# A change to a kernel

A Trainium2 kernel in raw Bass. Each change is traced through the code before it is run; then its result is given, and at the end why.

## The inputs

From the reference program:

~~~python
D_MODEL = 2048
BATCH = 1
SEQ = 256
DEPTH = 1
DILATED_GROUPS = ((128, 1), (512, 4), (2048, 16))
N_ATTN_GROUPS = len(DILATED_GROUPS)
HEADS_PER_GROUP = 4
HEAD_DIM = 128
N_ATTN_HEADS = N_ATTN_GROUPS * HEADS_PER_GROUP
QKV_W = N_ATTN_HEADS * HEAD_DIM
ATTN_OUT = HEADS_PER_GROUP * HEAD_DIM
REL_BUCKETS = 32
REL_MAX_DIST = 2048
D_INNER = 2 * D_MODEL
SSM_HEAD_DIM = 64
SSM_HEADS = D_INNER // SSM_HEAD_DIM
SSM_GROUPS = 8
HEADS_PER_SSM_GROUP = SSM_HEADS // SSM_GROUPS
D_STATE = 128
CONV_K = 4
CHUNK = 128
CONV_DIM = D_INNER + 2 * SSM_GROUPS * D_STATE
D_FF = ((8 * D_MODEL // 3 + 255) // 256) * 256
SPLITS = (QKV_W, QKV_W, QKV_W, D_INNER, CONV_DIM, SSM_HEADS, D_MODEL, D_MODEL)
N_IN = sum(SPLITS)
EPS = 1e-6
BRANCH_WIDTH = D_MODEL // 2
N_BRANCH = 3
PLE_DIM = 256
NORM_EPS = 1e-6
LRU_BLOCK = 64
LRU_BLOCKS = BRANCH_WIDTH // LRU_BLOCK
CONV_WIDTH = 4
LRU_C = 8.0
NSA_HEADS = BRANCH_WIDTH // HEAD_DIM
NSA_KV_HEADS = 2
CMP_BLOCK = 32
CMP_STRIDE = 16
def setup_inputs(seed=0):
    out = dict(first_inputs(seed))
    for name, value in second_inputs(seed + 1).items():
        if name != "x":
            out[name + "_2"] = value
    return out
def setup_inputs(seed=0):
    import zlib
    import numpy as np
    out = dict(_drawn_inputs(seed))
    spreads = {}
    factors = {'b_mod': 3.621,
     'conv_b': 8.0,
     'd_skip': 4.404,
     'ssm_norm_w': 3.161,
     'conv_b_2': 2.744,
     'lru_ba_2': 52.161,
     'lru_bx_2': 22.084,
     'cmp_pos_2': 8.0,
     'nsa_q_gain_2': 8.0,
     'nsa_k_gain_2': 8.0,
     'fox_q_gain_2': 8.0,
     'fox_k_gain_2': 8.0}
    for name, (base, spread) in spreads.items():
        noise = np.random.default_rng([zlib.crc32(name.encode()), seed]).standard_normal(out[name].shape)
        drawn = base * np.exp(spread * noise) if base else spread * noise
        out[name] = jnp.asarray(drawn.astype(out[name].dtype))
    for name, factor in factors.items():
        out[name] = (out[name] * factor).astype(out[name].dtype)
    return out
~~~

## The kernel

This version passes the check below. Parts that the changes do not touch are left out, as marked.

~~~python
from contextlib import ExitStack
import numpy as np
import concourse.bass as bass
from concourse import mybir
F32 = mybir.dt.float32
F32R = mybir.dt.float32r
ALU = mybir.AluOpType
ACT = mybir.ActivationFunctionType
AX = mybir.AxisListType
P = 128
S = 256
D = 2048
DT = D // P
# ... lines 14 to 19 left out
PHASES = [
    ("qkv", 36, 36), ("dt", 1, 1), ("gs", 16, 16),
# ... lines 22 to 30 stand in the diff
_c = _e = 0
for _n, _k, _r in PHASES:
    C0[_n], E0[_n] = _c, _e
    _c, _e = _c + _k, _e + _r
CHUNKS = _c
KFO = 11
# ... lines 37 to 46 left out
for _n, _k in CST:
# ... lines 48 to 56 left out
def first_and_second_block(nc, w16, w11, wm, cst_d, onehot, xt, pt, wab, cw2, out):
    ctx = ExitStack()
    with ctx:
        BASE = 16512
        CSTB = BASE + 98304
        W = CSTB + 9216
        def sb(name, shape, offset, dt=F32):
            return nc.alloc_sbuf_tensor_at(name, shape, dt, offset=offset)
        def sem(name):
            return ctx.enter_context(nc.semaphore(name))
        raw = sb("raw", [P, 4, 16, P], BASE)
        wlo = sb("wlo", [P, 4, 16, P], BASE, F32R)
        whi = sb("whi", [P, 4, 16, P], BASE + 32768, F32R)
        act2 = sb("act2", [P, DT, 2, S], BASE + 65536, F32R)
        act_hi, act_lo = act2[:, :, 0, :], act2[:, :, 1, :]
# ... lines 72 to 87 left out
        rstd = sb("rstd", [P, S], CSTB + 8192)
        def C(name, a=0, n=1):
            return cst[:, CO[name] + a:CO[name] + a + n]
# ... lines 91 to 102 left out
        qkv = sb("qkv", [P, 36, S], W)
# ... lines 104 to 143 left out
        tf = sb("tf", [P, 4, S], W + 90112)
# ... lines 145 to 170 stand in the diff
        kp_lo = sb("kp_lo", [P, 2, 32, 30], R2 + 35840, F32R)
        cw2s = sb("cw2s", [P, 2, 2, P], R2 + 43520)
        hc = sb("hc", [P, 2, 2, 30], R2 + 45568)
        hct = sb("hct", [30, 2, 256], R2 + 20480)
# ... lines 175 to 182 stand in the diff
        fx = sb("fx", [P, 24, S], R2)
# ... lines 184 to 187 left out
        m2_hi, m2_lo = m2_2[:, :, 0, :], m2_2[:, :, 1, :]
# ... lines 189 to 192 left out
        accp = ctx.enter_context(nc.psum_tensor("accp", [P, 2, 512], F32))
# ... lines 194 to 199 stand in the diff
        raw_in = [sem(f"raw_in{i}") for i in range(4)]
        hi_done = sem("hi_done")
        lo_done = sem("lo_done")
        used = sem("used")
        evac = sem("evac")
        summed = sem("summed")
        shaped = sem("shaped")
# ... lines 207 to 212 left out
        quarter = sem("quarter")
        quarter_hi = sem("quarter_hi")
        quarter_lo = sem("quarter_lo")
# ... lines 216 to 220 left out
        rq, rm, rv, rs = sem("rms_squares"), sem("rms_sum"), sem("rms_recip"), sem("rms_root")
        acts_ok = sem("acts_ok")
# ... lines 223 to 237 left out
        y_mm, y_ev, sq_ok = sem("y_mm"), sem("y_ev"), sem("sq_ok")
# ... lines 239 to 245 stand in the diff
            "conv", "weights", "mm", "gates", "logs", "exps", "squares", "roots", "y"))
        lam_x = sem("lam")
        yb_ok = sem("yb_ok")
# ... lines 249 to 251 left out
        hn_ok = sem("head_normed")
# ... lines 253 to 259 stand in the diff
        YB = (3, 4, 0, 1)
        B2, _b = {}, 0
# ... lines 262 to 265 left out
        NSA_N = [0, 2, 4, 6, 12, 16]
# ... lines 267 to 282 stand in the diff
        MORDER = [0, 4, 1, 5, 2, 6, 3, 7] + list(range(8, 24))
        MSTAGES = [(0, 13, mraw_a, 4), (13, 16, mraw_b, 4), (16, 19, mraw_b, 4), (19, 20, mraw_w, 2), (20, 24, mraw_c, 2)]
        MACC = (macc, macp)
# ... lines 286 to 339 left out
        def _(pool):
            def lo_quarter(n, src):
                pool.wait_ge(quarter_hi, n + 1)
                t = slice(4 * (n % 4), 4 * (n % 4) + 4)
# ... lines 344 to 363 stand in the diff
                if wide:
                    both = x2.rearrange("p a n -> p (a n)")
                    if not last:
                        pe.matmul(acc, wh, both, start=first, stop=False, skip_group_check=True)
                    mm = pe.matmul(acc[:, 0:S], wl, x2[:, 0, :], start=False, stop=False, skip_group_check=True)
                    if last:
                        mm = pe.matmul(acc, wh, both, start=first, stop=True, skip_group_check=True)
                else:
                    pe.matmul(acc[:, 0:S], wh, x2[:, 0, :], start=first, stop=False)
                    pe.matmul(acc[:, 0:S], wh, x2[:, 1, :], start=False, stop=False)
                    mm = pe.matmul(acc[:, 0:S], wl, x2[:, 0, :], start=False, stop=last)
# ... lines 375 to 380 stand in the diff
# ... lines 381 to 393 left out
            def first_chunk(c, e, n):
                def rhs(k):
                    if k % 4 == 0:
                        pe.wait_ge(quarter_lo, 4 * n + k // 4 + 1)
                    return acts(k)
                chunk(c, e, rhs)
# ... lines 400 to 541 left out
            def late(rhs, k0, sm, n):
                def f(k):
                    if k == k0:
                        pe.wait_ge(sm, n)
                    return rhs(k)
                return f
# ... lines 548 to 590 left out
            def sixteen(ph, rhs=acts, first=None):
                def part(i):
                    for j in range(8):
                        chunk(C0[ph] + j + 8 * i, E0[ph] + j + 8 * i, first if first and i + j == 0 else rhs)
                part(0)
                for i in range(1, 2):
                    part(i)
            def halves(c, e, rhs, kts, ms=1):
                pe.wait_ge(lo_done, c + 1)
                for h in range(2):
                    n = 8 // kts // ms
                    for r in range(n):
                        eh = e + (h * n + r)
                        pe.wait_ge(*out_of(eh - 1))
                        for m in range(ms):
# ... lines 606 to 630 stand in the diff
# ... lines 631 to 634 left out
                for t in range(4):
                    for w in range(2):
                        mm = pe.matmul(pw[:, t, w * S:(w + 1) * S], wabs[:, t, w, :], uc[:, 4 * i + t, :], start=True, stop=True)
# ... lines 638 to 644 stand in the diff
# ... lines 645 to 648 left out
                src = hq_[:, n % 2, :] if cols == 512 else kcs[:, 0, :]
                pe.matmul(pw[:, 5, 0:cols], ones[:, :], src, start=True, stop=True).then_inc(hm, 1)
# ... lines 651 to 669 left out
            for j in range(8):
# ... lines 671 to 675 left out
                for h in range(2):
                    for k in range(4 * h, 4 * h + 4):
                        kk = 8 * (j % 4) + k
                        wh, wl = (w[:, c % 4, 2 * k:2 * k + 2, :].rearrange("p a n -> p (a n)") for w in (whi, wlo))
# ... lines 680 to 682 left out
                    mm.then_inc(used, 1)
            pe.wait_ge(*out_of(E0["cmp"] + 2))
# ... lines 685 to 691 stand in the diff
                pe.matmul(pw[:, 0, 0:30], cw2s[:, 0, m, :], hc[:, 0, m, :], start=m == 0, stop=m == 1)
            for x in range(2):
                for m in range(2):
# ... lines 695 to 701 stand in the diff
# ... lines 702 to 748 left out
            def attention(b0, b1, ph):
                att_logits(b0)
                for b in range(b0, b1):
# ... lines 752 to 767 stand in the diff
                if 2 <= c < 18 and c % 2 == 0:
                    head_sum(6 + c // 2)
# ... lines 770 to 780 stand in the diff
# ... lines 781 to 789 left out
        def _(act):
            def hi(c):
# ... lines 792 to 794 left out
                if c >= 4:
                    act.wait_ge(used, 2 * (c - 4) + 2)
                k = KFO if C0["fo"] <= c < C0["lx"] else 16
                act.activation(whi[:, c % 4, 0:k, :], raw[:, c % 4, 0:k, :], ACT.Copy).then_inc(hi_done, 1)
# ... lines 799 to 806 stand in the diff
# ... lines 807 to 809 left out
            act.activation(cact[:, :], C("c", 0, 16), ACT.Silu).then_inc(cact_ok, 1)
            act.wait_ge(x_in, 16)
            act.activation(sqT[:, :, :], xT[:, :, :], ACT.Square).then_inc(rq, 1)
# ... lines 813 to 932 left out
            def shape(e, buf, func, **kw):
                act.wait_ge(*out_of(e + 1))
                act.activation(buf, buf, func, **kw).then_inc(shaped, 1)
# ... lines 936 to 982 left out
            act.wait_ge(acts_ok, 4)
            act.wait_ge(used, 2 * C0["fo"])
            act.wait_ge(x1_st, 16)
            act.dma_start(x1r[:, :, :].rearrange("p k n -> p (k n)"), x1_d).then_inc(x1_in, 16)
            for i in range(0, 8):
                for m in range(2):
# ... lines 989 to 998 stand in the diff
                    for j in range(4):
                        c, e = C0[ph] + j + 4 * i, E0[ph] + j + 4 * i
# ... lines 1001 to 1012 stand in the diff
            for i in range(2):
                for j in range(4):
# ... lines 1015 to 1026 left out
                    if j == 0:
                        act.wait_ge(lru_mm, i + 1)
                        if not i:
                            act.dma_start(wabs[:, :, :, :], wab[:, 4:8]).then_inc(wab_in, 16)
                        for t in range(4):
# ... lines 1032 to 1039 stand in the diff
            split_hi(c + 2)
            act.wait_ge(spx, 2)
            act.activation(sft[32:40, 1, :], sft[32:40, 0, :], ACT.Exp, scale=-1.0).then_inc(spe, 1)
            act.wait_ge(*out_of(E0["bf"] + 1))
            act.activation(zf[0:24, :], zf[0:24, :], ACT.Sigmoid).then_inc(zf_ok, 1)
# ... lines 1045 to 1054 left out
            for c in range(20):
# ... lines 1056 to 1059 left out
                if c - 2 in NSA_N:
                    if c == 2:
                        act.wait_ge(gn_ok, 1)
                    act.wait_ge(*out_of(E0["nq"] + c))
# ... lines 1064 to 1066 left out
            for j in range(8):
                split_hi(C0["cmp"] + j + 1)
# ... lines 1069 to 1080 stand in the diff
                               pw[:, 2 + n % 2, :].rearrange("p (m t d) -> p m t d", m=2, t=2), ACT.Copy).then_inc(tp_ev, 1)
            act.wait_ge(kc_mm, 1)
            act.activation(kcT[:, :], pw[:, 0, 0:30], ACT.Copy)
            act.activation(kcs[:, 0, :], pw[:, 0, 0:30], ACT.Square).then_inc(hq, 1)
# ... lines 1085 to 1091 stand in the diff
                    kind, h0, q = BATCH[b]
                    n = P * (q + 1) if kind else 15
                    l = (lg3 if kind == 3 else lg2)[:, b % 2]
                    act.wait_ge(aA, 8 + b + 1)
                    for r in range(4):
# ... lines 1097 to 1104 stand in the diff
                    pt = (pT3 if kind == 3 else pT2)[:, b % 2].rearrange("p (r t) n -> p r t n", t=2)
                    rows, k = (P, q + 1) if kind else (15, 1)
# ... lines 1107 to 1117 stand in the diff
                if 3 <= c < 19 and c % 2:
                    head_root(7 + (c - 3) // 2, hr_[:, :], he_[:, :])
                if 2 <= c < 18 and c % 2 == 0:
                    act.wait_ge(*out_of(E0["fx"] + c))
                    head_squares(6 + c // 2, two(fx, c - 2))
                if c >= 19 and c % 2:
                    copy_out(8 + (c - 19) // 2, vn3[:, :, c - 19:c - 17, :])
# ... lines 1125 to 1134 stand in the diff
            for c in range(2):
                split_hi(C0["ple"] + c + 1)
                for h in range(2):
                    act.wait_ge(used, 2 * (C0["ple"] + c) + h + 1)
# ... lines 1139 to 1150 left out
        def _(dve):
# ... lines 1152 to 1158 left out
            def split_lo(c):
                lo(c + 1)
            def add(c, e, out):
                dve.wait_ge(used, 2 * c + 2)
                dve.tensor_reduce(out, accp[:, e % 2, :].rearrange("p (a n) -> p n a", a=2), AX.X, ALU.add).then_inc(summed, 1)
# ... lines 1164 to 1173 left out
            def pair(hi, lo, src):
                dve.tensor_copy(hi, src)
                dve.drain()
                return dve.tensor_tensor(lo, src, hi.bitcast(F32), ALU.subtract)
# ... lines 1178 to 1186 left out
            def newton(r, v, tmp):
                dve.tensor_tensor(tmp, r, r, ALU.mult)
                dve.drain()
                dve.tensor_tensor(tmp, tmp, v, ALU.mult)
                dve.drain()
                dve.tensor_scalar(tmp, tmp, -0.5, 1.5, ALU.mult, ALU.add)
                dve.drain()
                dve.tensor_tensor(r, r, tmp, ALU.mult)
                dve.drain()
# ... lines 1196 to 1262 left out
            def low_quarter(n, src):
                dve.wait_ge(quarter_hi, n + 1)
                t = slice(4 * (n % 4), 4 * (n % 4) + 4)
                dve.tensor_tensor(act_lo[:, t, :], src[:, t, :], act_hi[:, t, :].bitcast(F32), ALU.subtract).then_inc(quarter_lo, 1)
# ... lines 1267 to 1511 left out
            for i in range(0, 8):
                for m in range(2):
# ... lines 1514 to 1519 left out
                    fin = Cd("fin", i * 2 + m)
# ... lines 1521 to 1523 left out
                    dve.tensor_scalar(sqt, sqt, fin, None, ALU.mult)
# ... lines 1525 to 1556 stand in the diff
                ins = dve.memset(ub2[:, n, 0:3], 0.0)
# ... lines 1558 to 1570 left out
            for i in range(2):
# ... lines 1572 to 1593 left out
                for t in range(4):
                    dve.wait_ge(*out_of(E0["lg"] + 4 * i + t + 1))
                    dve.tensor_tensor(gl[:, t, :], gl[:, t, :], lt[:, t, :], ALU.mult)
                    dve.drain()
# ... lines 1598 to 1633 stand in the diff
            f = slice(32, 40)
# ... lines 1635 to 1666 left out
            for c in range(2, 20):
# ... lines 1668 to 1677 left out
                if c == 14:
# ... lines 1679 to 1686 stand in the diff
# ... lines 1687 to 1705 left out
            def att_scale(b):
# ... lines 1707 to 1723 left out
                for r in range(4):
                    ins = dve.tensor_scalar(l[:, r, :], l[:, r, :], r_[:, r:r + 1], None, ALU.mult)
                ins.then_inc(aB, 1)
            def att_moved(b):
# ... lines 1728 to 1730 left out
# ... lines 1731 to 1770 stand in the diff
# ... lines 1771 to 1798 left out
def tiles(w, kt=16):
    k, m = w.shape
    return w.reshape(k // P // kt, kt, P, m // P, P).transpose(3, 0, 2, 1, 4)
# ... lines 1802 to 1821 left out
def pack(a):
    f = lambda n: np.asarray(a[n])
    w_in = f("w_in")[0]
    chunks = [tiles(w_in[:, 0:4608])]
# ... lines 1826 to 1839 left out
    w2 = f("w_in_2")[0]
    b2 = f("b_in_2")[0]
    o2, at2 = {}, 0
    for name, n in (("lx", 1024), ("lg", 1024), ("q", 1024), ("kv", 1536), ("bg", 24), ("ng", 1024),
                    ("fx", 3072), ("ff", 8), ("fg", 1024), ("mg", 6144)):
        o2[name] = slice(at2, at2 + n)
        at2 += n
    mg = [slice(o2["mg"].start + 2048 * b, o2["mg"].start + 2048 * b + 2048) for b in range(3)]
    def gates(v):
        out = np.zeros(v.shape[:-1] + (P,), v.dtype)
        out[..., 0:24] = v[..., o2["bg"]]
        out[..., 32:40] = v[..., o2["ff"]]
        return out
# ... lines 1853 to 1863 stand in the diff
    w16 = np.concatenate([c.reshape(-1, P, 16, P) for c in chunks])
# ... lines 1865 to 1874 left out
    put("fin", per_tile(f("final_norm_w")))
# ... lines 1876 to 1885 left out
    put("b2", per_tile(np.concatenate(order)))
# ... lines 1887 to 1892 left out
    for name, src in (("gnq", "nsa_q_gain_2"), ("gnk", "nsa_k_gain_2"), ("gfq", "fox_q_gain_2"), ("gfk", "fox_k_gain_2")):
        put(name, f(src)[0][:, None])
    put("ln2", per_tile(f("ln_gain_2")[0]))
# ... lines 1896 to 1912 left out
def kernel(**inputs):
# ... lines 1914 to 1919 left out
    args = [nc.dram_tensor(k, arrays[k].shape, _mybir.dt.float32, kind="ExternalInput").ap() for k in _NAMES]
    args.append(nc.dram_tensor("out_dram", (P, DT * S), _mybir.dt.float32, kind="ExternalOutput").ap())
# ... lines 1922 to 1925 left out
~~~

## The check

Each version is built for the chip and then run in the instruction-level simulator with its race detector on. The run must end, and the outputs must be finite and agree with the reference within bounds. A version can fail by a data race, a semaphore race, a deadlock, NaN or inf, wrong values, a read of memory that it has not written, or a refusal by the build. The simulator fills memory that was never written with NaN and refuses most reads of bytes that still belong to an earlier tile.

## Change 1, to the kernel above

~~~diff
--- before.py
+++ after.py
@@ -22,9 +22,8 @@
     ("ssm0", 40, 40), ("sp0", 16, 16), ("ssm1", 40, 40), ("sp1", 16, 16),
     ("ap", 4, 8), ("ga", 16, 16), ("wo", 16, 16),
     ("fi", 88, 88), ("fo", 64, 16),
-    ("lx", 8, 8), ("lg", 8, 8), ("wba", 8, 16), ("mga", 16, 16),
-    ("bf", 1, 1), ("nq", 20, 20), ("cmp", 8, 2), ("ng", 8, 8), ("wbb", 8, 16), ("mgb", 16, 16),
-    ("fx", 24, 24), ("fg", 8, 8), ("wbc", 8, 16), ("mgc", 16, 16),
+    ("lx", 8, 8), ("lg", 8, 8), ("bf", 1, 1), ("nq", 20, 20), ("cmp", 8, 2), ("bra", 24, 32),
+    ("ng", 8, 8), ("fx", 24, 24), ("brb", 24, 32), ("fg", 8, 8), ("brc", 24, 32),
     ("w2", 16, 16), ("ple", 2, 8), ("pg", 16, 16),
 ]
 C0, E0 = {}, {}
@@ -145,26 +144,28 @@
         hf = sb("hf", [P, 2, S], W + 94208)
         x1r = sb("x1r", [P, DT, S], BASE + 81920)
         ssum = sb("ssum", [P, 2, S], W + 96256)
-        x2T = sb("x2T", [P, DT, S], W)
+        x2T = sb("x2T", [P, DT, S], W + 49152)
+        root3 = sb("root3", [P, S], W + 12288)
         accM = sb("accM", [P, DT, S], W + 16384)
-        sqF = sb("sqF", [P, DT, S], W + 49152)
+        sqF = sb("sqF", [P, DT, S], W + 65536)
         yb2 = sb("yb2", [P, 8, 2, S], W + 32768, F32R)
         yb_hi, yb_lo = yb2[:, :, 0, :], yb2[:, :, 1, :]
-        gate = sb("gate", [P, 8, S], W + 40960)
         R2 = W + 49152
-        proj = sb("proj", [P, DT, S], R2)
+        stat = sb("stat", [P, 6, S], R2)
         tm2 = sb("tm2", [P, 4, S], W + 98304)
         t3 = sb("t3", [P, 2, S], W + 102400)
-        uc = sb("uc", [P, 8, S], R2)
-        gl = sb("gl", [P, 4, S], R2 + 8192)
-        lr, li, lt, la, lw = (sb(n, [P, 4, S], R2 + 12288 + 4096 * k) for k, n in enumerate(("lr", "li", "lt", "la", "lw")))
-        wabs = sb("wabs", [P, 4, 2, P], R2 + 32768)
-        ub2 = sb("ub2", [P, 2, 259], R2 + 36864)
+        uc = sb("uc", [P, 8, S], R2 + 20480)
+        gl = sb("gl", [P, 4, S], R2 + 28672)
+        lw = sb("lw", [P, 4, S], R2 + 32768)
+        lr, li, lt = (sb(n, [P, 4, S], W + 4096 * k) for k, n in enumerate(("lr", "li", "lt")))
+        la = sb("la", [P, 4, S], W + 98304)
+        wabs = sb("wabs", [P, 4, 2, P], R2 + 36864)
+        ub2 = sb("ub2", [P, 2, 259], R2 + 40960)
         lcon = sb("lcon", [P, 6, 8], CSTB + 7968)
         zf = sb("zf", [P, S], CSTB + 6272)
         gn = sb("gn", [P, 2, 24], CSTB + 7296)
         cn = sb("cn", [P, 2, 8], CSTB + 7488)
-        sft = sb("sft", [P, 5, S], W + 32768)
+        sft = sb("sft", [P, 5, S], W + 4096)
         nk = sb("nk", [P, 20, S], R2)
         kp = sb("kp", [P, 2, 32, 30], R2 + 20480)
         kp_hi = sb("kp_hi", [P, 2, 32, 30], R2 + 28160, F32R)
@@ -175,8 +176,8 @@
         vcn = sb("vcn", [15, 2, P], R2 + 46080)
         kcT = sb("kcT", [P, 30], R2 + 47104)
         kcs = sb("kcs", [P, 5, 30], R2 + 47232)
-        hq_ = sb("hsq", [P, 2, 512], W + 32768)
-        hr_, hv_, ht_, he_ = (sb(n, [P, 512], W + 36864 + 2048 * k) for k, n in enumerate(("hroot", "hval", "htmp", "hrec")))
+        hq_ = sb("hsq", [P, 2, 512], W)
+        hr_, hv_, ht_, he_ = (sb(n, [P, 512], W + 4096 + 2048 * k) for k, n in enumerate(("hroot", "hval", "htmp", "hrec")))
         lg2 = sb("lg2", [P, 2, 4, S], R2 + 20480)
         pT2 = sb("pT2", [P, 2, 8, P], R2 + 28672)
         vn2 = sb("vn2", [P, 2, 4, P], R2 + 36864)
@@ -194,6 +195,7 @@
         pw = ctx.enter_context(nc.psum_tensor("pw", [P, 6, 512], F32))
         x1_d = nc.dram_tensor("x1_d", [P, DT * S], F32, kind="Internal").ap()
         ac_d = nc.dram_tensor("ac_d", [SG, 8 * S], F32, kind="Internal").ap()
+        x1f_d = nc.dram_tensor("x1f_d", [P, DT * S], F32, kind="Internal").ap()
         gs_d = nc.dram_tensor("gs_d", [P, DT * S], F32, kind="Internal").ap()
         br_d = nc.dram_tensor("br_d", [4, 3 * 512], F32, kind="Internal").ap()
         bw_d = nc.dram_tensor("bw_d", [4, P, 3 * 512], F32, kind="Internal").ap()
@@ -239,7 +241,7 @@
         ssq_mm, ssq_v, ssq_r, grp = sem("ssq_mm"), sem("ssq_v"), sem("ssq_r"), sem("grp_done")
         gs_st, gs_in = sem("gs_st"), [sem("gs_in0"), sem("gs_in1")]
         x1_st, x1_in = sem("x1_st"), sem("x1_in")
-        mg_ok, hid_ok, m2_ok, mgb_ok, x1_ok, gs_used = (sem(n) for n in ("mg_ok", "hid_ok", "m2_ok", "mgb_ok", "x1_ok", "gs_used"))
+        mg_ok, hid_ok, m2_ok, x1_ok, gs_used, x1f_st = (sem(n) for n in ("mg_ok", "hid_ok", "m2_ok", "x1_ok", "gs_used", "x1f_st"))
         pad_ok = sem("pad_ok")
         out_ok, out_st = sem("out_ok"), sem("out_st")
         uc_ok, wab_in, lru_mm, lru_g, lru_l, lru_e, lru_w, lru_q, lru_y = (sem("lru_" + n) for n in (
@@ -253,7 +255,7 @@
         hct_mm, hct_ev = sem("hidden_turned"), sem("hidden_moved")
         p_ok, p_land, h_ok = sem("p_ok"), sem("p_land"), sem("h_ok")
         SH0, _p = {}, 0
-        for name, n in (("ga", 16), ("fi", 44), ("mga", 16), ("mgb", 16), ("mgc", 16), ("pg", 16)):
+        for name, n in (("ga", 16), ("fi", 44), ("pg", 16)):
             SH0[name] = _p
             _p += n
         NMOD1 = 8
@@ -267,16 +269,27 @@
         BATCH = [(kind, 4 * g, q) for g in range(2) for q in (1, 0) for kind in range(3)]
         BATCH += [(3, 4 * g, q) for g in range(2) for q in (1, 0)]
         NSA_B = 12
-        RIDES = {b: [b + 1] for b in range(1, 7)} | {NSA_B + b: [2 * b, 2 * b + 1] for b in range(4)}
+        RIDES = {b: [2 * b + 2, 2 * b + 3] for b in range(10)} | {10: [22], 11: [23]}
+        RIDES |= {NSA_B + b: [4 * b + n for n in range(4)] for b in range(4)}
         CLOSED = [n for n, b in enumerate(BATCH) if b[0] >= 2]
         UNITS = [(j, q) for j in range(4) for q in (1, 0)]
         GS = [[3 + 2 * u, 4 + 2 * u] if u < 5 else [8 + u] for u in range(8)]
-        SUMS = ("qkv", "dt", "sp0", "sp1", "ga", "wo", "fi", "fo", "wba", "mga", "wbb", "mgb", "wbc", "mgc", "w2", "pg")
-        FREED, _n = [], {True: 0, False: 0}
+        SUMS = ("qkv", "dt", "sp0", "sp1", "ga", "wo", "fi", "fo", "w2", "pg")
+        TRIPLES = ("lx",)
+        FREED, WIDE, REGION, SHARED, _n = [], [], [], [], {True: 0, False: 0}
         for name, _, r in PHASES:
-            for _ in range(r):
-                _n[name in SUMS] += 1
-                FREED.append((name in SUMS, _n[name in SUMS]))
+            for i in range(r):
+                by_dve = name in SUMS or name[:2] == "br" and i % 4 >= 2
+                _n[by_dve] += 1
+                triple = name in TRIPLES and i < 3
+                e = len(FREED)
+                REGION.append(((e + 1) % 2 if triple and i == 0 else E0[name] % 2 if triple else e % 2, 1 if triple and i == 2 else 0))
+                SHARED.append(1 if triple and i == 1 else 0)
+                WIDE.append(name in SUMS and not triple)
+                FREED.append((by_dve, _n[by_dve]))
+        def acc_of(e):
+            bank, half = REGION[e]
+            return accp[:, bank, :] if WIDE[e] else accp[:, bank, half * S:half * S + S]
         def out_of(n):
             by_dve, count = FREED[n - 1]
             return (summed if by_dve else evac), count
@@ -344,20 +357,17 @@
                 nc.gpsimd.tensor_tensor(act_lo[:, t, :], src[:, t, :], act_hi[:, t, :].bitcast(F32), ALU.subtract).then_inc(quarter_lo, 1)
             for m in range(4, 8):
                 lo_quarter(m, sq1)
-            for m in range(8, 12):
-                lo_quarter(m, accM)
         @block.tensor
         def _(pe):
             def chunk(c, e, rhs, nk=16, start=True, stop=True):
                 if start and e >= 2:
                     pe.wait_ge(*out_of(e - 1))
                 pe.wait_ge(lo_done, c + 1)
-                wide = FREED[e][0]
                 for k in range(nk):
                     x2 = rhs(k)
                     wh, wl = whi[:, c % 4, k, :], wlo[:, c % 4, k, :]
                     first, last = start and k == 0, stop and k == nk - 1
-                    mm = product(accp[:, e % 2, :], wh, wl, x2, first, last, wide)
+                    mm = product(acc_of(e), wh, wl, x2, first, last, WIDE[e])
                     if k == 7 or k == nk - 1:
                         mm.then_inc(used, 1)
             def product(acc, wh, wl, x2, first, last, wide):
@@ -375,6 +385,21 @@
                 return mm
             def acts(k):
                 return act2[:, k]
+            def triple(c, e, n):
+                pe.wait_ge(*out_of(e))
+                for q in range(4):
+                    pe.wait_ge(quarter_lo, 4 * n + q + 1)
+                    for i in range(3):
+                        if q == 0:
+                            pe.wait_ge(lo_done, c + i + 1)
+                        for k in range(4 * q, 4 * q + 4):
+                            wh, wl = whi[:, (c + i) % 4, k, :], wlo[:, (c + i) % 4, k, :]
+                            acc = acc_of(e + i)
+                            pe.matmul(acc, wh, act_hi[:, k, :], start=k == 0 and i < 2, stop=False, skip_group_check=True)
+                            pe.matmul(acc, wh, act_lo[:, k, :], start=False, stop=False, skip_group_check=True)
+                            mm = pe.matmul(acc, wl, act_hi[:, k, :], start=False, stop=k == 15, skip_group_check=True)
+                        if q == 3:
+                            mm.then_inc(used, 2)
             def mod_block(n):
                 pe.wait_ge(macc_ok, n + 1)
                 if n:
@@ -606,25 +631,25 @@
                             for k in range(kts):
                                 kk = 8 * h + (r * ms + m) * kts + k
                                 x2 = rhs(k)
-                                acc = accp[:, eh % 2, m * S:(m + 1) * S] if ms > 1 else accp[:, eh % 2, :]
-                                mm = product(acc, whi[:, c % 4, kk, :], wlo[:, c % 4, kk, :], x2, k == 0, k == kts - 1, ms == 1)
+                                acc = accp[:, eh % 2, m * S:(m + 1) * S]
+                                mm = product(acc, whi[:, c % 4, kk, :], wlo[:, c % 4, kk, :], x2, k == 0, k == kts - 1, False)
                     mm.then_inc(used, 1)
-            def branch(ph, n):
-                if n == 7:
-                    pe.wait_ge(acts_ok, n)
-                def half(i):
-                    for j in range(4):
-                        def rhs(k):
-                            if n > 7 and i + j == 0 and k % 4 == 0:
-                                pe.wait_ge(yb_ok, 2 * (n - 8) + k // 4 + 1)
-                            return yb2[:, k]
-                        halves(C0["wb" + ph] + j + 4 * i, E0["wb" + ph] + 2 * j + 8 * i, rhs, 8)
-                half(0)
-                for i in range(1, 2):
-                    half(i)
-                sixteen("mg" + ph)
-            first_chunk(C0["lx"], E0["lx"], 2)
-            for j in range(1, 8):
+            def branch_chunk(ph, n):
+                c, e = C0["br" + ph] + n, E0["br" + ph] + n // 3 * 4 + n % 3
+                if n % 3 < 2:
+                    chunk(c, e, acts)
+                    return
+                def rhs(k):
+                    if n == 2 and ph == "a" and k == 0:
+                        pe.wait_ge(acts_ok, 7)
+                    if n == 2 and ph == "b" and k == 0:
+                        pe.wait_ge(yb_ok, 8)
+                    if n == 2 and ph == "c":
+                        pe.wait_ge(yb_ok, 8 + k + 1)
+                    return yb2[:, k]
+                halves(c, e, rhs, 8)
+            triple(C0["lx"], E0["lx"], 2)
+            for j in range(3, 8):
                 chunk(C0["lx"] + j, E0["lx"] + j, acts)
             for i in range(2):
                 chunk(C0["lg"] + 4 * i, E0["lg"] + 4 * i, acts)
@@ -638,7 +663,6 @@
                 mm.then_inc(lru_mm, 1)
                 for j in range(1, 4):
                     chunk(C0["lg"] + 4 * i + j, E0["lg"] + 4 * i + j, acts)
-            branch("a", 7)
             chunk(C0["bf"], E0["bf"], acts)
             def head_sum(n, cols=512):
                 pe.wait_ge(hq, n + 1)
@@ -685,7 +709,7 @@
             for n in range(4):
                 mm = pe.transpose(pw[:, 4, 30 * n:30 * n + 30], hct[0:30, n // 2, n % 2 * P:n % 2 * P + P], ident[0:30, 0:30])
             mm.then_inc(hct_mm, 1)
-            chunk(C0["ng"], E0["ng"], acts)
+            branch_chunk("a", 0)
             pe.wait_ge(cw2_in, 16)
             pe.wait_ge(hct_ev, 1)
             for m in range(2):
@@ -695,7 +719,7 @@
                     mm = pe.matmul(pw[0:15, 1, x * P:(x + 1) * P], hc[:, 1, m, 15 * x:15 * x + 15], cw2s[:, 1, m, :], start=m == 0, stop=m == 1)
             mm.then_inc(kc_mm, 1)
             transposes([nk[:, n, :] for n in (14, 15, 18, 19)], 6)
-            chunk(C0["ng"] + 1, E0["ng"] + 1, acts)
+            branch_chunk("a", 1)
             head_sum(6, 30)
             def att_logits(b):
                 kind, h0, q = BATCH[b]
@@ -752,16 +776,16 @@
                     if b + 1 < b1:
                         att_logits(b + 1)
                     rides = RIDES.get(b, [])
-                    for c in rides[1:]:
-                        chunk(C0[ph] + c - 1, E0[ph] + c - 1, acts)
+                    for n in rides[:-1]:
+                        branch_chunk(ph, n)
                     if b > b0:
                         att_values(b - 1)
-                    for c in rides[-1:]:
-                        chunk(C0[ph] + c, E0[ph] + c, acts)
+                    branch_chunk(ph, rides[-1])
                     att_turn(b)
                 att_values(b1 - 1)
-            attention(0, NSA_B, "ng")
-            branch("b", 8)
+            attention(0, NSA_B, "a")
+            for c in range(8):
+                chunk(C0["ng"] + c, E0["ng"] + c, acts)
             for c in range(25):
                 if c < 24:
                     chunk(C0["fx"] + c, E0["fx"] + c, acts)
@@ -770,11 +794,16 @@
                 if c >= 18 and c % 2 == 0:
                     pe.wait_ge(*out_of(E0["fx"] + c))
                     transposes([fx[:, c - 2, :], fx[:, c - 1, :]], c // 2 - 1)
-            attention(NSA_B, len(BATCH), "fg")
-            branch("c", 9)
+            attention(NSA_B, len(BATCH), "b")
+            for n in range(16, 24):
+                branch_chunk("b", n)
+            for c in range(8):
+                chunk(C0["fg"] + c, E0["fg"] + c, acts)
+            for n in range(24):
+                branch_chunk("c", n)
             merged2 = lambda k: m2_2[:, k]
             pe.wait_ge(m2_ok, 1)
-            sixteen("w2", merged2, late(merged2, 15, acts_ok, 10))
+            sixteen("w2", merged2, late(merged2, 15, acts_ok, 8))
             pe.wait_ge(p_ok, 1)
             for c in range(2):
                 halves(C0["ple"] + c, E0["ple"] + 4 * c, lambda k: p2[:, k], 2, ms=2)
@@ -799,8 +828,9 @@
             def split_hi(c):
                 hi(c + 1)
             def take(c, e, out, func=ACT.Copy, n=S, rows=P, **kw):
-                act.wait_ge(used, 2 * c + 2)
-                act.activation(out, accp[0:rows, e % 2, 0:n], func, **kw).then_inc(evac, 1)
+                act.wait_ge(used, 2 * (c + SHARED[e]) + 2)
+                bank, half = REGION[e]
+                act.activation(out, accp[0:rows, bank, half * S:half * S + n], func, **kw).then_inc(evac, 1)
             def root(n, o, v):
                 act.wait_ge(rv, n)
                 act.activation(o, v, ACT.Sqrt).then_inc(rs, 1)
@@ -989,10 +1019,14 @@
                     for q in range(4):
                         c = C0["fo"] + 4 * m + q + 8 * i
                         split_hi(c + 1)
+            act.wait_ge(rq, 3)
+            act.dma_start(x1f_d, x1r[:, :, :].rearrange("p k n -> p (k n)")).then_inc(x1f_st, 16)
             warm_root()
-            root(3, sqF[:, 3, :], sqF[:, 0, :])
-            root(4, rstd[:, :], sqF[:, 4, :])
+            root(3, rstd[:, :], stat[:, 2, :])
+            root(4, root3[:, :], stat[:, 3, :])
             for n in range(8, 12):
+                if n == 10:
+                    act.wait_ge(x1f_st, 16)
                 hi_quarter(n, accM)
             def biased(ph, n, dst, func):
                 for i in range(0, n):
@@ -1001,12 +1035,26 @@
                         split_hi(c + 1)
                         act.wait_ge(post, max(1, j + 4 * i))
                         take(c, e, dst(i, j), func, bias=Cd("b2", i * 4 + (B2[ph] + j)))
-            def branch(ph):
-                for c in range(C0["wb" + ph], C0["mg" + ph]):
-                    split_hi(c + 1)
-                for j in range(16):
-                    split_hi(C0["mg" + ph] + j + 1)
-                    shape(E0["mg" + ph] + j, tm2[:, j % 4, :], ACT.Sigmoid, bias=C("b2", B2["mg" + ph] + j))
+            def branch_take(ph, n):
+                split_hi(C0["br" + ph] + n + 1)
+                if n % 3 < 2:
+                    m = n // 3 * 2 + n % 3
+                    if m >= 4:
+                        act.wait_ge(*out_of(E0["br" + ph] + (m - 4) // 2 * 4 + 2 + m % 2 + 1))
+                    elif m == 0 and ph == "a":
+                        act.wait_ge(acts_ok, 7)
+                    elif m == 0:
+                        act.wait_ge(yb_ok, 8 if ph == "b" else 16)
+                    take(C0["br" + ph] + n, E0["br" + ph] + n // 3 * 4 + n % 3, tm2[:, m % 4, :], ACT.Sigmoid,
+                         bias=C("b2", B2["mg" + ph] + m))
+            def gate_take(ph, t):
+                split_hi(C0[ph] + t + 1)
+                done = 8 if ph == "fg" else 0
+                if t == 0:
+                    act.wait_ge(*out_of(E0["brb" if ph == "fg" else "bra"] + 32))
+                if t >= 4:
+                    act.wait_ge(yb_ok, done + t - 3)
+                take(C0[ph] + t, E0[ph] + t, tm2[:, t % 4, :], ACT.Silu, bias=C("b2", B2[ph] + t))
             act.wait_ge(pad_ok, 1)
             act.dma_start(wabs[:, :, :, :], wab[:, 0:4]).then_inc(wab_in, 16)
             biased("lx", 2, lambda i, j: ub2[:, j % 2, 3:259], ACT.Identity)
@@ -1032,8 +1080,6 @@
                             act.activation(lr[:, t, :], pw[:, t, 0:S], ACT.Sigmoid, bias=C("ba", 4 * i + t))
                             ins = act.activation(li[:, t, :], pw[:, t, S:2 * S], ACT.Sigmoid, bias=C("bx", 4 * i + t))
                         ins.then_inc(lru_g, 1)
-            act.wait_ge(acts_ok, 7)
-            branch("a")
             c, e = C0["bf"], E0["bf"]
             split_hi(c + 1)
             take(c, e, zf[:, :], ACT.Identity, bias=C("b2", B2["bf"]))
@@ -1069,12 +1115,9 @@
                 if j % 4 == 3:
                     c, e = C0["cmp"] + j, E0["cmp"] + j // 4
                     take(c, e, hct[0:30, j // 4, :], ACT.Silu, n=256, rows=30)
-            def gate_of(ph, c):
-                split_hi(C0[ph] + c + 1)
-                take(C0[ph] + c, E0[ph] + c, gate[:, c, :], ACT.Silu, bias=C("b2", B2[ph] + c))
             act.wait_ge(hct_mm, 1)
             act.activation(hc[:, :, :, :].rearrange("p x m n -> p (x m n)"), pw[:, 4, 0:120], ACT.Copy).then_inc(hct_ev, 1)
-            gate_of("ng", 0)
+            branch_take("a", 0)
             def copy_out(n, dst):
                 act.wait_ge(tp_mm, n + 1)
                 act.activation(dst.rearrange("p t m d -> p m t d"),
@@ -1085,7 +1128,7 @@
             act.activation(vcn[:, :, :].rearrange("p a n -> p (a n)"), pw[0:15, 1, 0:256], ACT.Copy).then_inc(kc_ev, 1)
             for n in range(2):
                 copy_out(6 + n, vn2[:, :, 2 * n:2 * n + 2, :])
-            gate_of("ng", 1)
+            branch_take("a", 1)
             head_root(6, kcs[:, 1, :], kcs[:, 2, :])
             def attention(b0, b1, ph):
                 for b in range(b0, b1):
@@ -1097,8 +1140,8 @@
                         kw = {"accum_out": sums[:, b % 2, r:r + 1]} if kind else {}
                         ins = act.activation(l[:, r, 0:n], l[:, r, 0:n], ACT.Exp, bias=nmx[:, b % 2, r:r + 1], **kw)
                     ins.then_inc(aX, 1)
-                    for c in RIDES.get(b, []):
-                        gate_of(ph, c)
+                    for n in RIDES[b]:
+                        branch_take(ph, n)
                     act.wait_ge(aT, 8 + b + 1)
                     if b - b0 >= 2:
                         act.wait_ge(aO, 8 + b - 1)
@@ -1107,11 +1150,11 @@
                     act.activation(pt[0:rows, :, 0:k, :],
                                    pw[0:rows, 2:4, :].rearrange("p b (r t n) -> p (b r) t n", r=2, t=2)[:, :, 0:k, :],
                                    ACT.Copy).then_inc(aC, 1)
-            attention(0, NSA_B, "ng")
-            act.wait_ge(acts_ok, 8)
-            branch("b")
+            attention(0, NSA_B, "a")
+            for t in range(8):
+                gate_take("ng", t)
             split_hi(C0["fx"] + 1)
-            act.wait_ge(mgb_ok, 1)
+            act.wait_ge(yb_ok, 8)
             for c in range(25):
                 if 0 < c < 24:
                     split_hi(C0["fx"] + c + 1)
@@ -1125,10 +1168,16 @@
                 if c < 24:
                     take(C0["fx"] + c, E0["fx"] + c, fx[:, c, :], ACT.Identity, bias=C("b2", B2["fx"] + c))
             copy_out(11, vn3[:, :, 6:8, :])
-            attention(NSA_B, len(BATCH), "fg")
-            act.wait_ge(acts_ok, 9)
-            branch("c")
-            act.wait_ge(acts_ok, 10)
+            attention(NSA_B, len(BATCH), "b")
+            for n in range(16, 24):
+                branch_take("b", n)
+            for t in range(8):
+                gate_take("fg", t)
+            act.wait_ge(yb_ok, 16)
+            act.dma_start(x2T[:, :, :].rearrange("p k n -> p (k n)"), x1f_d).then_inc(x1_in, 16)
+            for n in range(24):
+                branch_take("c", n)
+            act.wait_ge(acts_ok, 8)
             act.dma_start(p_in[:, :, :], pt).then_inc(p_land, 16)
             for j in range(16):
                 split_hi(C0["w2"] + j + 1)
@@ -1525,32 +1574,29 @@
                     dve.drain()
                     dve.scalar_tensor_tensor(ssum[:, 1:2, :], sqt, fin, ssum[:, 1:2, :], ALU.mult, ALU.add)
             dve.drain().then_inc(rq, 1)
-            v3, rec3, tmp, root3, rec4, w, v4, both = (sqF[:, k, :] for k in (1, 0, 2, 3, 4, 5, 7, 8))
+            v3, w, rec, rec3, tmp = (stat[:, k, :] for k in range(5))
             dve.wait_ge(rm, 3)
             dve.tensor_scalar(v3, pw[:, 4, 0:S], 1.0 / D, EPS, ALU.mult, ALU.add)
-            dve.drain()
-            dve.reciprocal(rec3, v3).then_inc(rv, 1)
             dve.tensor_scalar(w, pw[:, 4, S:2 * S], 1.0 / D, None, ALU.mult)
-            dve.tensor_tensor(lcon[:, 0:2, :].rearrange("p a k -> p (a k)"), C("fin", 0, 16), C("ln2", 0, 16), ALU.mult)
             dve.drain()
             dve.scalar_tensor_tensor(w, v3, EPS, w, ALU.mult, ALU.add)
             dve.drain()
-            dve.reciprocal(rec4, w)
-            dve.drain()
-            dve.tensor_tensor(rec4, rec4, v3, ALU.mult).then_inc(rv, 1)
-            dve.tensor_tensor(v4, w, rec3, ALU.mult)
+            dve.reciprocal(rec, w).then_inc(rv, 1)
+            dve.reciprocal(rec3, v3).then_inc(rv, 1)
+            dve.tensor_tensor(lcon[:, 0:2, :].rearrange("p a k -> p (a k)"), C("fin", 0, 16), C("ln2", 0, 16), ALU.mult)
             dve.wait_ge(rs, 3)
-            newton(root3, v3, tmp)
+            newton(rstd[:, :], w, tmp)
+            def normed(m):
+                for k in range(4 * m, 4 * m + 4):
+                    ins = dve.scalar_tensor_tensor(accM[:, k, :], x1r[:, k, :], lcon[:, k // 8, k % 8:k % 8 + 1], rstd[:, :], ALU.mult, ALU.mult)
+                ins.then_inc(quarter, 1)
+            normed(0)
+            for m in range(1, 4):
+                normed(m)
+                low_quarter(7 + m, accM)
+            low_quarter(11, accM)
             dve.wait_ge(rs, 4)
-            newton(rstd[:, :], v4, tmp)
-            dve.tensor_tensor(both, root3, rstd[:, :], ALU.mult)
-            dve.drain()
-            for m in range(4):
-                for k in range(4 * m, 4 * m + 4):
-                    ins = dve.scalar_tensor_tensor(accM[:, k, :], x1r[:, k, :], lcon[:, k // 8, k % 8:k % 8 + 1], both, ALU.mult, ALU.mult)
-                for k in range(4 * m, 4 * m + 4):
-                    ins2 = dve.scalar_tensor_tensor(x2T[:, k, :], x1r[:, k, :], C("fin", k), root3, ALU.mult, ALU.mult)
-                ins2.then_inc(quarter, 1)
+            newton(root3[:, :], v3, tmp)
             for _ in range(2):
                 dve.drain().then_inc(acts_ok, 1)
             for n in range(2):
@@ -1598,36 +1644,24 @@
                     ins = pair(yb_hi[:, 4 * i + t, :], yb_lo[:, 4 * i + t, :], gl[:, t, :])
                 ins.then_inc(lru_y, 1)
             dve.drain().then_inc(acts_ok, 1)
-            def branch(ph):
-                for j in range(16):
-                    c, e = C0["wb" + ph] + j // 2, E0["wb" + ph] + j
-                    if j % 2 == 0:
-                        split_lo(c + 1)
-                    dve.wait_ge(used, 2 * c + j % 2 + 1)
-                    dve.tensor_reduce(proj[:, j, :], accp[:, e % 2, :].rearrange("p (a n) -> p n a", a=2), AX.X, ALU.add).then_inc(summed, 1)
-                def merge(m):
-                    o = accM[:, m, :] if ph == "a" else t3[:, m % 2, :]
-                    dve.wait_ge(shaped, SH0["mg" + ph] + m + 1)
-                    ins = dve.tensor_tensor(o, proj[:, m, :], tm2[:, m % 4, :], ALU.mult)
-                    if ph != "a":
-                        dve.drain()
-                        ins = dve.tensor_tensor(o if ph == "c" else accM[:, m, :], o, accM[:, m, :], ALU.add)
-                    if ph == "c":
-                        dve.drain()
-                        ins = pair(m2_hi[:, m, :], m2_lo[:, m, :], o)
-                    return ins
-                for j in range(16):
-                    c, e = C0["mg" + ph] + j, E0["mg" + ph] + j
-                    split_lo(c + 1)
-                    add(c, e, tm2[:, j % 4, :])
-                    if j:
-                        ins = merge(j - 1)
-                if ph == "c":
-                    ins.then_inc(m2_ok, 1)
-                ins = merge(15)
-                if ph == "b":
-                    ins.then_inc(mgb_ok, 1)
-            branch("a")
+            def branch_post(ph, n):
+                split_lo(C0["br" + ph] + n + 1)
+                if n % 3 == 2:
+                    for h in range(2):
+                        m = n // 3 * 2 + h
+                        e = E0["br" + ph] + n // 3 * 4 + 2 + h
+                        o = accM[:, m, :] if ph == "a" else t3[:, h, :]
+                        dve.wait_ge(*out_of(e - 1))
+                        dve.wait_ge(used, 2 * (C0["br" + ph] + n) + h + 1)
+                        dve.tensor_tensor(o, acc_of(e), tm2[:, m % 4, :], ALU.mult).then_inc(summed, 1)
+                        if ph != "a":
+                            dve.drain()
+                            dve.tensor_tensor(o if ph == "c" else accM[:, m, :], o, accM[:, m, :], ALU.add)
+                        if ph == "c":
+                            dve.drain()
+                            ins = pair(m2_hi[:, m, :], m2_lo[:, m, :], o)
+                            if m == 14:
+                                ins.then_inc(m2_ok, 1)
             split_lo(C0["bf"] + 1)
             split_lo(C0["nq"] + 1)
             dve.wait_ge(*out_of(E0["bf"] + 1))
@@ -1679,8 +1713,8 @@
                     dve.tensor_tensor(kall(kp_lo), kall(kp), kall(kp_hi).bitcast(F32), ALU.subtract).then_inc(kp_ok, 1)
             for j in range(8):
                 split_lo(C0["cmp"] + j + 1)
-            split_lo(C0["ng"] + 1)
-            split_lo(C0["ng"] + 2)
+            branch_post("a", 0)
+            branch_post("a", 1)
             dve.wait_ge(kc_ev, 1)
             rms_root(None, pw[:, 5, 0:30], kcs[:, 3, :], P, kcs[:, 1, :], sems=((hm, 7), hv, (hr, 7), kcs[:, 4, :], kcs[:, 2, :]))
             dve.scalar_tensor_tensor(kcT[:, :], kcT[:, :], C("gnk"), kcs[:, 1, :], ALU.mult, ALU.mult)
@@ -1731,40 +1765,47 @@
                 dve.wait_ge(aO, 8 + b + 1)
                 dve.tensor_copy((fx if kind == 3 else nk)[:, h0:h0 + 4, q * P:(q + 1) * P],
                                 pw[:, 4, :].rearrange("p (r n) -> p r n", r=4)).then_inc(aF, 1)
-            def gated(ph, src, g):
-                t = slice(4 * g, 4 * g + 4)
-                dve.wait_ge(*out_of(E0[ph] + 4 * g + 4))
-                dve.drain()
-                dve.tensor_tensor(src[:, t, :], src[:, t, :], gate[:, t, :], ALU.mult)
+            def gated(ph, src, t):
+                dve.wait_ge(*out_of(E0[ph] + t + 1))
+                dve.drain()
+                dve.tensor_tensor(src[:, t, :], src[:, t, :], tm2[:, t % 4, :], ALU.mult)
                 dve.drain()
                 pair(yb_hi[:, t, :], yb_lo[:, t, :], src[:, t, :]).then_inc(yb_ok, 1)
-            def attention(b0, b1, ph, src):
+            def attention(b0, b1, ph):
                 att_bias(b0)
                 for b in range(b0, b1):
                     if b + 1 < b1:
                         att_bias(b + 1)
                     att_scale(b)
-                    rides = RIDES.get(b, [])
-                    for c in rides[1:]:
-                        split_lo(C0[ph] + c)
+                    rides = RIDES[b]
+                    for n in rides[:-1]:
+                        branch_post(ph, n)
                     if b > b0:
                         att_moved(b - 1)
-                    for c in rides[-1:]:
-                        split_lo(C0[ph] + c + 1)
-                    if b == (b0 + b1) // 2 + 1:
-                        gated(ph, src, 0)
+                    branch_post(ph, rides[-1])
                 att_moved(b1 - 1)
-                gated(ph, src, 1)
-                dve.drain().then_inc(acts_ok, 1)
-            attention(0, NSA_B, "ng", nk)
-            branch("b")
+            attention(0, NSA_B, "a")
+            for t in range(8):
+                split_lo(C0["ng"] + t + 1)
+                gated("ng", nk, t)
             for c in range(24):
                 split_lo(C0["fx"] + c + 1)
                 if 3 <= c < 19 and c % 2:
                     n = (c - 3) // 2
                     head_norm(7 + n, two(fx, 2 * n), C("gfq") if n < 4 else C("gfk"))
-            attention(NSA_B, len(BATCH), "fg", fx)
-            branch("c")
+            attention(NSA_B, len(BATCH), "b")
+            for n in range(16, 24):
+                branch_post("b", n)
+            for t in range(8):
+                split_lo(C0["fg"] + t + 1)
+                gated("fg", fx, t)
+            for n in range(24):
+                branch_post("c", n)
+                if n == 2:
+                    dve.wait_ge(x1_in, 32)
+                if n % 3 == 2:
+                    for k in range(n // 3 * 2, n // 3 * 2 + 2):
+                        dve.scalar_tensor_tensor(x2T[:, k, :], x2T[:, k, :], C("fin", k), root3[:, :], ALU.mult, ALU.mult)
             dve.drain().then_inc(acts_ok, 1)
             dve.wait_ge(p_land, 16)
             pair(p_hi[:, :, :], p_lo[:, :, :], p_in[:, :, :]).then_inc(p_ok, 1)
@@ -1853,11 +1894,14 @@
     wb = f("w_branch_2")[0]
     def branch(b):
         return wb[b].reshape(8, P, 8, 2, P).transpose(2, 1, 3, 0, 4).reshape(8, P, 16, P)
+    def merged(b):
+        gate, proj = tiles(w2[:, mg[b]]), branch(b)
+        return np.stack([gate[0::2], gate[1::2], proj[:, None]], 1).reshape(24, 1, P, 16, P)
     hidden = f("cmp_w1_2")[0].reshape(8, 8, P, 256).transpose(0, 2, 1, 3).reshape(8, 1, P, 16, P)
-    chunks += [tiles(w2[:, o2["lx"]]), tiles(w2[:, o2["lg"]]), branch(0), tiles(w2[:, mg[0]]),
-               tiles(gates(w2)), tiles(w2[:, o2["q"]]), tiles(w2[:, o2["kv"]]), hidden,
-               tiles(w2[:, o2["ng"]]), branch(1), tiles(w2[:, mg[1]]),
-               tiles(w2[:, o2["fx"]]), tiles(w2[:, o2["fg"]]), branch(2), tiles(w2[:, mg[2]]),
+    chunks += [tiles(w2[:, o2["lx"]]), tiles(w2[:, o2["lg"]]),
+               tiles(gates(w2)), tiles(w2[:, o2["q"]]), tiles(w2[:, o2["kv"]]), hidden, merged(0),
+               tiles(w2[:, o2["ng"]]), tiles(w2[:, o2["fx"]]), merged(1),
+               tiles(w2[:, o2["fg"]]), merged(2),
                tiles(f("w_out_2")[0]),
                f("w_ple_2")[0].reshape(2, P, 2, 8, P).transpose(2, 1, 3, 0, 4).reshape(2, P, 16, P),
                tiles(f("w_ple_gate_2")[0])]
~~~

### Trace

1. Hunks in order.
- PHASES: `wba/mga`, `wbb/mgb` and `wbc/mgc` become `bra`, `brb`, `brc` of (24, 32), with `bra` and `brb` placed later.
- Addresses: `x2T`, `root3`, `sqF`, `stat`, `uc`, `gl`, `lw`, `lr/li/lt`, `la`, `wabs`, `ub2`, `sft`, `hq_` and `hr_..he_` are placed or moved; `gate` and `proj` go.
- `x1f_d` and `x1f_st` are new; `mgb_ok` and part of `SH0` go.
- RIDES, SUMS, WIDE, REGION, SHARED, `acc_of`.
- Pool: four `lo_quarter` calls removed.
- PE: `triple`, `branch_chunk`, narrow `halves`, new order, `acts_ok` 10 to 8.
- ACT: `take` by REGION, x1r store, roots, `branch_take`, `gate_take`, x2T load.
- DVE: norm rewritten, `branch_post`, per-tile `gated`, x2T scaling.
- `pack`: `merged`.

2. Triple banks. The rows before `lx` sum to 36+1+16+40+16+40+16+8+16+16+88+16 = 309. REGION for 309 is bank 0 half 0, for 310 bank 1 half 0, for 311 bank 1 half 1. Does the third group lose or inherit data? `start=k==0 and i<2` makes group 310 start before 311's first matmul. The Trainium skill's page on PSUM says a starting matmul clears the bits of the whole bank, and that a group on disjoint columns then overwrites. Group 311 therefore overwrites first and accumulates after.

3. Triple release. `pe.wait_ge(*out_of(e))` is FREED[308], the last `fo` sum; DVE sums in order, so both banks are free. At q=3 each chunk gives `then_inc(used, 2)`, so `used` reaches 2c+2, 2c+4, 2c+6. `take` of row 310 waits 2(c+1+1)+2 = 2c+6, so ACT reads bank 1 only after both groups end. Row 312 (bank 0) waits FREED[310], and row 313 (bank 1) waits FREED[311]. No collision. The skill's overview says compute semaphores increment by 1; whether the builder accepts 2 is not shown, so a small risk stays.

4. Triple deadlock? At q=0, PE needs `lo_done` c+3 before any take. ACT at j=0 runs `split_hi(c + 1)`, which is hi(c+2), ahead of its take. The DVE `lx` loop is left out; every printed DVE loop of this form splits before it waits. The deciding line is unseen, and nothing printed shows a hang.

5. Norm algebra. v3 = mean+EPS and w = EPS·v3 + mean of scaled squares. The old `both` = sqrt(1/v3)·sqrt(v3/w) = sqrt(1/w), which is the new `rstd`. `rec` raises `rv` to 3 and `rec3` to 4; ACT's roots read stat 2 and stat 3, the same slots. `newton` gets w and v3 respectively. The values match.

6. x1r sits at BASE+81920, under act2 tiles 8 to 15. Does `hi_quarter(10)` destroy it early? It writes tiles 8..11, the bytes of x1r tiles 0..7. It waits `x1f_st` 16, so the store has landed, and presumably `quarter` 11 (its body is left out), by which `normed(0)` to `normed(2)` have read tiles 0..11. `hi_quarter(11)` covers tiles 8..15 after `normed(3)`. `low_quarter(10)` waits `quarter_hi` 11. `quarter_lo` goes 9 to 12 on DVE after Pool's 8, which PE consumed long before.

7. Low W area. lr, li, lt take W to W+12288; root3 is W+12288..13312; accM starts at W+16384. `sft` spans W+4096..9216, `hq_` W..4096, `hr_..he_` W+4096..12288. None reaches root3, and the old x2T held all of W..16384 until the end, so no hidden live buffer should be there. Could ACT write `hq_` while DVE reads `lr`, now that `acts_ok` 7 comes later? ACT first passes `act.wait_ge(spx, 2)`, whose DVE work follows the `bf` take and, in DVE's own order, the LRU block. `sft` under `hr_`: ACT waits `gn_ok` at c=2 before the squares, and the root comes after the squares.

8. R2 area. uc 20480..28672, gl ..32768, lw ..36864, wabs ..40960, ub2 40960..43032; cw2s at 43520 is clear. `la` shares tm2's 4096 bytes at W+98304; the first tm2 write in branch a waits `acts_ok` 7, after the LRU. Whether left-out LRU lines use tm2 cannot be seen.

9. yb2 (W+32768..49152) must now live from the LRU to the end of `bra`. `sft`, `hq_` and `gate` have left that range. `gated("ng")` writes yb2 only after the evacuation of an `ng` chunk, which PE issues after all of `bra`; its matmuls complete in order. `fg` after `brb` has the same shape.

10. Branch rows. n=0,1 are gates, rows 0,1; n=2 gives rows 2,3; n=3 starts row 4. `by_dve` is i%4>=2, in agreement. `halves` increments `used` once per h, and DVE waits 2c+h+1. `out_of(e - 1)` is FREED[e-2], the gate of the same m, so tm2 is written before it is read. The multiply has one PSUM operand, legal for VectorE. For m=4, ACT waits row E0+2 (m=0); m=15 waits row E0+23 (m=11). Correct slots.

11. Rides. b=0 gives 2,3; b=5 gives 12,13; b=9 gives 20,21; then 22, 23. Batches 12..15 give 0..15 and the tail 16..23. Cycle? At b=2, PE's chunk 7 needs the lo split from `branch_post(5)`, DVE's last at b=1, which follows `att_moved(0)`. ACT's n=6 waits DVE post 2 at b=0. PE's n=3 waits DVE post 2, which needs only aX(0). At b=13, chunk 6 needs post 4 and chunk 5 needs post 3, both earlier. No cycle appears.

12. Split chain. `cmp` ends at hi(bra+1); each later step adds one chunk, through ng, fx, brb, fg and brc to w2+1, on ACT and on DVE.

13. Gates. `gate_take` t=0 waits all 32 rows of the branch; for `ng`, t=4 waits `yb_ok` 1 and t=7 waits 4, and for `fg` 8 more, so each slot was consumed. Branch b starts after `yb_ok` 8, c after 16. PE at c, n=2, waits 9+k per tile.

14. x2T. Its load into R2..16384 waits `yb_ok` 16, after the last reads of fx; `proj` held those bytes beside m2 before, so m2 is elsewhere. DVE waits `x1_in` 32 before scaling, and the scaling covers k=0..15 over eight trips.

15. Counts. `acts_ok`: 6, LRU 7, end 8; both waits say 8. `m2_ok` fires at m=14 and k=15 waits 8. `shaped` loses the mg entries on both engines. `merged` stacks gate 2g, gate 2g+1, proj g into 24 chunks, in PHASES order; kk = 8h+k matches `branch`.

16. Weighing. No printed line fails. The riskiest new access is group 311 sharing bank 1 with 310, closed by `start=k==0 and i<2` together with the SHARED offset in `take`. Left over are the increment by 2, the unseen DVE `lx` loop and unseen users of tm2. The forecast is a pass.

Verdict before the run: it passes the check (chance of passing: 75 in 100).

### Result

The version passed the check.

## Why change 1 passed

A near version failed with a data race:

~~~text
PsumBankConflict: PSUM bank conflict (core 0): Activation READ(accp) and the earlier PE WRITE(accp) both use PSUM bank 1, partitions 0-31, and nothing orders them: the earlier instruction is PE instruction #13090 and engine Activation is only synchronized with PE instructions through #13078.
Prior Instruction I-15551 :  PE Matmult out=[dt.float32@accp_set+768:[[1024, 128], [1, 256]]] in=[dt.float32r@act2_52_set+7680:[[8192, 128], [1, 256]], dt.float32r@wlo_50_set+8064:[[8192, 128], [1, 128]]] start_tensor_calc=False stop_tensor_calc=True tile_size=(128, 128) tile_position=(0, 0)  update:S[used]+=2
[cut]
~~~

From that version to this one:

~~~diff
--- before.py
+++ after.py
@@ -277,5 +277,5 @@
         SUMS = ("qkv", "dt", "sp0", "sp1", "ga", "wo", "fi", "fo", "w2", "pg")
         TRIPLES = ("lx",)
-        FREED, WIDE, REGION, _n = [], [], [], {True: 0, False: 0}
+        FREED, WIDE, REGION, SHARED, _n = [], [], [], [], {True: 0, False: 0}
         for name, _, r in PHASES:
             for i in range(r):
@@ -285,4 +285,5 @@
                 e = len(FREED)
                 REGION.append(((e + 1) % 2 if triple and i == 0 else E0[name] % 2 if triple else e % 2, 1 if triple and i == 2 else 0))
+                SHARED.append(1 if triple and i == 1 else 0)
                 WIDE.append(name in SUMS and not triple)
                 FREED.append((by_dve, _n[by_dve]))
@@ -828,5 +829,5 @@
                 hi(c + 1)
             def take(c, e, out, func=ACT.Copy, n=S, rows=P, **kw):
-                act.wait_ge(used, 2 * c + 2)
+                act.wait_ge(used, 2 * (c + SHARED[e]) + 2)
                 bank, half = REGION[e]
                 act.activation(out, accp[0:rows, bank, half * S:half * S + n], func, **kw).then_inc(evac, 1)
~~~

The likeliest place to break is bank 1 of `accp`. In `triple`, row 310 uses its left half and row 311 its right half, so ACT's read of row 310 must follow every matmul of row 311.

`take` waits for `used` at `2 * (c + SHARED[e]) + 2`. With `SHARED` 1 for row 310 and C the first `lx` chunk, that is 2C+6. The count gets there only with the last matmul of the third chunk, because each chunk adds 2 when `q == 3`.

The near version waited `2 * c + 2`, which is 2C+4 and is met when the second chunk ends. Its message fits: the write at `accp_set+768` is the right half of bank 1 and carries `S[used]+=2`. ACT was synchronized through #13078 and the writer is #13090. The gap of 12 is the third chunk's last quarter, four k of three matmuls.

The deciding rule is in the PSUM skill page and agrees with the message: two engines may not use one bank and quadrant at once, even at disjoint columns. In bank 1 the clear is safe because `start=k==0 and i < 2` spares row 311, so it cannot wipe row 310's bits.

On a chip. No chip run of this version is shown, and a pass in the simulator leaves that open.

The trace in hindsight. Step 3 decided it: it found the wait of 2c+6 that the near version lacks, and step 16 named that line.

Step 6 says "`hi_quarter(11)` covers tiles 8..15"; it covers act2 tiles 12..15, the bytes of x1r tiles 8..15. Step 11 says post 2 "needs only aX(0)"; `branch_post` also waits on `out_of(e - 1)` and on `used`. Neither upsets the conclusion.

The pass settles, for builder and simulator, the increment by 2 and the absence of a deadlock or of a clash in reused bytes. Steps 4, 7, 8 and 14 rested partly on left-out lines: the DVE `lx` loop, other buffers in W, users of tm2 and the address of m2.

To carry over. When two accumulation groups are open at once in column halves of one PSUM bank, on the same partitions, check that the first half's read is ordered against every matmul of the other half (here by waiting for the last one), and that no group but the first clears the bank's bits.
